# A change to a kernel

A Trainium2 kernel in raw Bass. Each change is traced through the code before it is run; then its result is given, and at the end why.

## The inputs

From the reference program:

~~~python
D_MODEL = 2048
BATCH = 1
SEQ = 256
DEPTH = 1
MEM_LEN = 256
MEM_HEADS = 4
MEM_HEAD_DIM = D_MODEL // MEM_HEADS
SC_W = D_MODEL // 4
SC_K = 3
RW_HEAD_DIM = 64
RW_W = D_MODEL // 4
RW_HEADS = RW_W // RW_HEAD_DIM
RW_LORA_W = 96
RW_LORA_A = 96
RW_LORA_G = 256
RW_DECAY_SCALE = math.exp(-0.5)
RW_LN_EPS = 64e-5
RET_HEADS = 4
RET_DK = 128
RET_DV = 2 * RET_DK
RET_CHUNK = 128
RET_LN_EPS = 1e-5
NSA_HEADS = 8
NSA_KV_HEADS = 2
NSA_DH = 64
NSA_GROUP = NSA_HEADS // NSA_KV_HEADS
CMP_LEN = 32
CMP_STRIDE = 16
CMP_HIDDEN = 256
SEL_BLOCK = 64
SEL_TOP = 16
WINDOW = 512
Q_BLOCK = 128
FFN_DIM = 5632
FFN_K = 3
ROPE_THETA = 10000.0
EPS = 1e-6
N_BRANCH = 4
SC_SIZES = (SC_W, SC_W, SC_W)
RW_SIZES = (RW_W, RW_W, RW_W, RW_LORA_W, RW_LORA_A, RW_LORA_G)
RET_SIZES = (RET_HEADS * RET_DK, RET_HEADS * RET_DK, RET_HEADS * RET_DV, RET_HEADS * RET_DV)
NSA_SIZES = (NSA_HEADS * NSA_DH,) + (NSA_KV_HEADS * NSA_DH,) * 6 + (NSA_HEADS * 3,)
GATE_SIZES = (D_MODEL,) * N_BRANCH
~~~

The reference program's inputs, by name, type and shape:

~~~text
x: float32 [1, 256, 2048]
mem: float32 [1, 256, 2048]
positions: int32 [1, 256]
ln_mix_pre: float32 [1, 2048]
ln_mix_post: float32 [1, 2048]
ln_mem_q: float32 [1, 2048]
ln_mem_kv: float32 [1, 2048]
ln_mem_post: float32 [1, 2048]
ln_ffn_pre: float32 [1, 2048]
ln_ffn_post: float32 [1, 2048]
w_in: float32 [1, 2048, 16088]
sc_conv: float32 [1, 3, 512]
rw_mu: float32 [1, 1984]
rw_w0: float32 [1, 512]
rw_w2: float32 [1, 96, 512]
rw_a0: float32 [1, 512]
rw_a2: float32 [1, 96, 512]
rw_g2: float32 [1, 256, 512]
rw_k_k: float32 [1, 512]
rw_k_a: float32 [1, 512]
rw_r_k: float32 [1, 8, 64]
rw_lnx_g: float32 [1, 512]
rw_lnx_b: float32 [1, 512]
nsa_cmp_pos: float32 [1, 2, 32, 64]
nsa_cmp_w1: float32 [1, 2, 2048, 256]
nsa_cmp_w2: float32 [1, 2, 256, 64]
w_branch: float32 [1, 2560, 2048]
w_out: float32 [1, 2048, 2048]
mem_wq: float32 [1, 2048, 2048]
mem_wkv: float32 [1, 2048, 4096]
mem_wo: float32 [1, 2048, 2048]
ffn_w_up: float32 [1, 2048, 11264]
ffn_conv_w: float32 [1, 3, 11264]
ffn_conv_b: float32 [1, 11264]
ffn_w_down: float32 [1, 5632, 2048]
~~~

## The kernel

This version passes the check below. Parts that the changes do not touch are left out, as marked.

~~~python
import math
from contextlib import ExitStack
import numpy as np
import concourse.bass as bass
from concourse import mybir
D = 2048
T = 256
P = 128
KT = D // P
MEM_HEADS, MEM_DH = 4, 512
RW_TILES, RW_CH = 4, 64
NCH = T // RW_CH
# ... lines 13 to 23 left out
def constant_columns():
# ... lines 25 to 36 left out
    cols["rot64"] = rot
# ... lines 38 to 80 left out
NVEC = sum(c for _, c in VEC)
# ... lines 82 to 99 left out
SCALED = [("shift", 0), ("shift", 1), ("shift", 2), ("shift", 3), ("shift", 4), ("sc", 0), ("sc", 1), ("sc", 2), ("sc", 3),
          ("kv", 0), ("kv", 1), ("q", 0), ("rq", 0), ("rk", 0), ("rg", 0), ("rg", 1)]
SCALED = {key: n + 1 for n, key in enumerate(SCALED)}
# ... lines 103 to 120 left out
def program(nc, A, const_dram, decay_dram, const_at, out):
    f32, i32 = mybir.dt.float32, mybir.dt.int32
    ALU, ACT, AX = mybir.AluOpType, mybir.ActivationFunctionType, mybir.AxisListType
    MUL, ADD, SUB, MAX, MIN = ALU.mult, ALU.add, ALU.subtract, ALU.max, ALU.min
    ctx = ExitStack()
    with ctx:
# ... lines 127 to 129 left out
        def sem(name):
            if name not in sems:
                sems[name] = ctx.enter_context(nc.semaphore(name))
            return sems[name]
        NC = const_dram.shape[1]
        cst = sb("cst", [P, NC])
        vec = sb("vec", [P, NVEC])
# ... lines 137 to 151 left out
        trig = part(20480, 2, 2, T)
# ... lines 153 to 155 left out
        def cc(name):
            a, n = const_at[name]
            return cst[:, a:a + n]
        def vv(name, i=0, n=1, rows=P):
            a, _ = VEC_AT[name]
            return vec[0:rows, a + i:a + i + n]
# ... lines 162 to 166 left out
        sm = ctx.enter_context(nc.psum_tensor("sm", [P, 6, 512], f32))
# ... lines 168 to 182 left out
        qn = slab(23056, 1024, T)
# ... lines 184 to 253 left out
        def bc(ap, n):
            return ap.unsqueeze(1).to_broadcast([ap.shape[0], n, ap.shape[1]])
# ... lines 256 to 263 left out
        def _(sp):
            def load_x(q):
                sp.dma_start(xT[:, 4 * q:4 * q + 4, :], A["xT"][:, 4 * q:4 * q + 4, :]).then_inc(sem(f"x_loaded{q}"), 16)
# ... lines 267 to 279 left out
            load_half(0, 0, A["w_rw"][MIX[0][1]])
            load_half(1, 0, A["w_rw"][MIX[1][1]])
            load_x(1)
            load_x(2)
            load_half(0, 1, A["w_rw"][MIX[0][1]])
            load_half(1, 1, A["w_rw"][MIX[1][1]])
# ... lines 286 to 290 left out
            for n, (what, i) in enumerate(MIX):
# ... lines 292 to 297 left out
                if n >= 2:
                    load(n, A[src][j], one)
                if n == 6:
                    sp.dma_start(posi[:, :], A["positions"].to_broadcast([P, T])).then_inc(sem("pos_loaded"), 16)
                    sp.dma_start(lora[0:96, 0:2, :], A["lora_wa"]).then_inc(sem("lora_loaded"), 16)
                    sp.dma_start(lora[:, 2:4, :], A["lora_g"]).then_inc(sem("lora_loaded"), 16)
                    sp.dma_start(arena[:, 27152:27536], A["w_cmp2"]).then_inc(sem("lora_loaded"), 16)
            for j in range(KT):
                load(M_WOUT + j, A["w_out"][j], one)
                if j == 1:
                    sp.wait_ge(sem("half_used"), 2 * (M_WOUT - 3) + 2)
                    sp.dma_start(memn, A["memT"]).then_inc(sem("mem_loaded"), 16)
                if j == 3:
                    sp.wait_ge(sem("half_used"), 2 * (M_WOUT - 3) + 2)
                    sp.dma_start(res, A["xT"]).then_inc(sem("x_loaded0"), 16)
            for j in range(KT):
                load(M_MK + j, A["w_mk"][j], one)
            for base, name, count in ((M_MV, "w_mv", 4), (M_WQ, "w_q", 4), (M_WO, "w_o", 4), (M_UP, "w_up", 22),
                                      (M_DOWN, "w_dn", 2)):
                loop(base, count, 4, [(lambda i, j=j: A[name][i * 4 + j]) for j in range(4)])
            for j in range(8, 11 * QUADS):
                if j == 12:
                    sp.wait_ge(sem("res_turned"), 16)
                    sp.dma_start(post, A["post"].to_broadcast([P, D])).then_inc(sem("post_loaded"), 16)
                load(M_DOWN + j, A["w_dn"][j], one)
# ... lines 323 to 327 left out
        def _(pe):
# ... lines 329 to 385 left out
            def merged_turned(g):
                pe.wait_ge(sem("merged"), g + 1)
                for k in range(4):
                    for s in range(2):
                        c = k % 2 * T + s * P
                        mm = pe.transpose(sm[:, 4 + k // 2, c:c + P], merged[:, s, (4 * g + k) * P:(4 * g + k + 1) * P],
                                          cc("ident"))
# ... lines 393 to 406 left out
            def compressed_sums():
                for kv in range(2):
                    pe.wait_ge(outd, AT["cmp", 0] + 3 + kv)
                    for t in range(2):
                        for l in range(2):
                            mm = pe.matmul(sm[:, 5, 256 + 60 * kv + 30 * t:286 + 60 * kv + 30 * t],
                                           hidY[kv][:, 256 * l + P * t:256 * l + P * t + P], cc("add30"),
# ... lines 414 to 457 left out
            def go(n, h=0):
                while at_half[0] < 2 * n + h:
                    mix_half(*divmod(at_half[0], 2))
                    at_half[0] += 1
            def sumsq(src, need, first, done, tiles=KT):
                for k in range(tiles):
                    if k % 4 == 0:
                        pe.wait_ge(sem(need), first + k // 4)
                    mm = pe.matmul(sm[:, 5, 0:T], cc("ones128"), src[:, k, :], start=k == 0, stop=k == tiles - 1)
                mm.then_inc(sem(done), 1)
            def per_head(fn):
                for g in range(16):
                    for h in range(2):
                        mm = fn(slice(64 * h, 64 * h + 64), (g + 8 * h) % 16)
# ... lines 472 to 481 left out
            def rw_lora():
# ... lines 483 to 485 left out
                for s in range(2):
                    mm = pe.matmul(sm[:, 5, 256 + s * 24:256 + s * 24 + 24], gsig[96:120, s * P:(s + 1) * P],
                                   cc("ident")[96:120, 96:120], start=True, stop=True)
# ... lines 489 to 504 left out
            def rw_kk():
                pe.wait_ge(sem("rw_kk_sq"), 1)
                for j in range(2):
                    mm = pe.matmul(sm[:, 2 + j, :], cc("ones64"), tmp[:, j * 512:(j + 1) * 512], start=True, stop=True)
                mm.then_inc(sem("rw_kk_mm"), 1)
            def rw_bonus():
                pe.wait_ge(sem("rw_g_out"), 1)
                pe.wait_ge(sem("rw_ready"), 1)
                for j in range(2):
                    mm = pe.matmul(sm[:, j, :], cc("ones64"), Zr[:, j * 512:(j + 1) * 512], start=True, stop=True)
# ... lines 515 to 545 left out
            def four(base, off, fn):
                rows = [slice(64 * h, 64 * h + 64) for h in range(2)]
# ... lines 548 to 579 left out
            def rw_mean():
                pe.wait_ge(sem("rw_y_out"), NCH)
                for j in range(2):
                    mm = pe.matmul(sm[:, j, :], cc("ones64"), Yc[:, j * 512:(j + 1) * 512], start=True, stop=True)
                mm.then_inc(sem("rw_norm_mm"), 1)
            def rw_var():
                pe.wait_ge(sem("rw_ysq"), 1)
                for j in range(2):
                    mm = pe.matmul(sm[:, 2 + j, :], cc("ones64"), Xm[:, j * 512:(j + 1) * 512], start=True, stop=True)
                mm.then_inc(sem("rw_norm_mm"), 1)
            def nsa_dup():
                pe.wait_ge(sem("scaled"), SCALED["kv", 0])
                for kv in range(2):
                    for g in range(2):
                        mm = pe.matmul(sm[:, 4 + kv, g * T:(g + 1) * T], cc(f"dup{g}"), kvr[:, kv, :],
                                       start=True, stop=True)
                mm.then_inc(sem("nsa_dup_mm"), 1)
            def nsa_rot_k():
                pe.wait_ge(sem("scaled"), SCALED["kv", 1])
                pe.wait_ge(sem("nsa_blk"), 2)
                pe.matmul(sm[:, 4, 0:T], cc("rot64"), kvr[:, 2, :], start=True, stop=True)
                mm = pe.matmul(sm[:, 4, T:2 * T], cc("rot64"), kvr[:, 4, :], start=True, stop=True)
                mm.then_inc(sem("nsa_rope_mm"), 1)
            def nsa_dup_k():
                pe.wait_ge(sem("nsa_ready"), 1)
                for b in range(2):
                    for g in range(2):
                        mm = pe.matmul(sm[:, 4 + b, g * T:(g + 1) * T], cc(f"dup{g}"), kvr[:, 2 + 2 * b, :],
                                       start=True, stop=True)
                mm.then_inc(sem("nsa_dupk_mm"), 1)
            def nsa_vtok():
                pe.wait_ge(sem("nsa_kx"), 1)
                for b in range(2):
                    for s in range(2):
                        mm = pe.transpose(sm[:, 4, (2 * b + s) * P:(2 * b + s + 1) * P],
                                          kvr[:, 3 + 2 * b, s * P:(s + 1) * P], cc("ident"))
                mm.then_inc(sem("nsa_vtok_mm"), 1)
            def nsa_cmp_out():
                pe.wait_ge(sem("nsa_hid"), 1)
                pe.wait_ge(sem("nsa_hidV"), 1)
                pe.wait_ge(sem("nsa_vtok"), 1)
                for k in range(2):
                    mm = pe.matmul(sm[:, 4, 0:30], cw2k[:, k, :], hidK[:, k, :], start=k == 0, stop=k == 1)
                mm.then_inc(sem("nsa_cmp_mm"), 1)
                for g in range(2):
                    for k in range(2):
                        mm = pe.matmul(sm[0:64, 5, g * 64:g * 64 + 64],
                                       hidV[:, k, g].rearrange("p h c -> p (h c)"), cw2v[:, k, :],
                                       start=k == 0, stop=k == 1)
                mm.then_inc(sem("nsa_cmp_mm"), 1)
# ... lines 630 to 643 stand in the diff
                        mm = pe.matmul(sm[:, 4, (2 * q + s) * 30:(2 * q + s + 1) * 30], qn[:, q, s * P:(s + 1) * P],
                                       kcx[:, q // 2].rearrange("p h c -> p (h c)"), start=True, stop=True)
                mm.then_inc(sem("nsa_cmps_mm"), 1)
            def nsa_cmp_T():
                pe.wait_ge(sem("nsa_cmp_arg"), 2)
                for q in range(4):
                    for s in range(2):
                        u = 4 * q + 2 * s
                        mm = pe.transpose(sm[0:64, 4 + q // 2, (q % 2) * T + s * P:(q % 2) * T + s * P + P],
                                          pcs[:, u:u + 2].rearrange("p h c -> p (h c)"), cc("ident"))
                mm.then_inc(sem("nsa_cmpT_mm"), 1)
            def unit_scores(u):
                q, b = divmod(u, 2)
                if u:
                    pe.wait_ge(sem("nsa_p"), u)
                else:
                    pe.wait_ge(sem("rw_yc"), 2)
                k = kx[:, b, q // 2]
                pe.matmul(sm[:, 0, 0:256], qn[:, q, 0:P], k[:, :, 0:P], start=True, stop=True)
                pe.matmul(sm[:, 1, :], qn[:, q, P:T], k, start=True, stop=True).then_inc(sem("nsa_s_mm"), 1)
            def unit_T(u):
                pe.wait_ge(sem("nsa_p_scaled"), u + 1)
                if u:
                    pe.wait_ge(sem("nsa_pT"), u)
                for h in range(2):
                    pe.transpose(sm[:, 2, h * T:h * T + P], pu[:, h * P:(h + 1) * P], cc("ident"))
                    pe.transpose(sm[:, 2, h * T + P:h * T + T], pu[:, 256 + h * T:256 + h * T + P], cc("ident"))
                    mm = pe.transpose(sm[:, 3, h * P:(h + 1) * P], pu[:, 256 + h * T + P:256 + h * T + T], cc("ident"))
                mm.then_inc(sem("nsa_T_mm"), 1)
            def unit_pv(u):
                q, b = divmod(u, 2)
                g = q // 2
                if b == 0:
                    if q == 0:
                        pe.wait_ge(sem("nsa_pcT"), 1)
                    if q >= 2:
                        pe.wait_ge(sem("nsa_o"), q - 1)
                pe.wait_ge(sem("nsa_pT"), u + 1)
                for h in range(2):
                    r = slice(64 * h, 64 * h + 64)
# ... lines 684 to 709 left out
            def ret_sum(src, need, val, name):
                pe.wait_ge(sem(need), val)
                for h in range(4):
                    mm = pe.matmul(sm[:, 4 + h // 2, h % 2 * T:h % 2 * T + T], cc("ones128"), src[:, 2 * h, :],
# ... lines 714 to 732 left out
            for t in range(2):
                mm = pe.matmul(sm[:, 5, t * P:t * P + 64], rstd[:, t * P:(t + 1) * P], cc("ident")[:, 0:64],
# ... lines 735 to 767 left out
            go(32)
            rw_level(5)
            go(32, 1)
            rw_level2(5)
            go(33, 1)
            rw_chunk_a(0)
            go(34)
            rw_chunk_b(0)
            go(34, 1)
            rw_chunk_c(0)
            nsa_rot_k()
            go(35)
            rw_chunk_a(1)
            go(35, 1)
            rw_chunk_b(1)
            nsa_dup_k()
            go(36)
            rw_chunk_c(1)
            go(36, 1)
            rw_chunk_a(2)
            nsa_vtok()
            go(37)
            rw_chunk_b(2)
            go(37, 1)
            rw_chunk_c(2)
            go(38)
            rw_chunk_a(3)
            go(38, 1)
            rw_chunk_b(3)
            compressed_sums()
            go(39)
            rw_chunk_c(3)
            go(39, 1)
            nsa_cmp_out()
            go(40)
            rw_mean()
            go(40, 1)
# ... lines 805 to 812 stand in the diff
                go(46 + 3 * u // 2, u % 2)
                if u:
                    unit_pv(u - 1)
                unit_scores(u)
                if u == 0:
                    go(46, 1)
                    nsa_cmp_T()
                go(47 + 3 * u // 2, u % 2)
                unit_T(u)
            go(58)
            unit_pv(7)
            go(61, 1)
            ret_scores()
            go(63)
            ret_out()
            go(66)
            ret_sum(osq, "rv_mean", 1, "ret_mm")
            for g in range(1, GROUPS):
                go(M_GATES + GROUP_CHUNKS * g + 3)
                merged_turned(g - 1)
            go(NMIX)
            prod_out = sem("prod_out")
            one = lambda k, v: v
            def high_products(m, h, at, x, k0, n, dst, start, stop=False):
                pe.wait_ge(sem("hi_done"), at(2, 2 * m + h + 1))
                w = wsplit[(2 * m + h) % 4]
                for k in range(n):
                    mm = pe.matmul(dst, w[:, 0, k, :], x[:, k0 + k, :], start=start and k == 0,
                                   stop=stop and k == n - 1, skip_group_check=True)
                return mm
            def low_products(m, h, at, x, k0, n, dst, stop):
                pe.wait_ge(lo_done, at(2, 2 * m + h + 1))
                w = wsplit[(2 * m + h) % 4]
                for k in range(n):
                    mm = pe.matmul(dst[:, T:2 * T], w[:, 1, k, :], x[:, k0 + k, 0:T], start=False,
                                   stop=stop and k == n - 1, skip_group_check=True)
                return mm
# ... lines 850 to 891 left out
            def y_norm(value):
                pe.wait_ge(sem("y_acc"), value)
                pe.matmul(sm[:, 5, 0:T], cc("ones128"), acc, start=True, stop=True).then_inc(sem("norm_mm"), 1)
# ... lines 895 to 940 left out
            def turned(h):
                pe.wait_ge(sem("ma_pn"), h + 1)
                for m in range(2):
                    for s in range(2):
                        mm = pe.transpose(sm[:, 2, m * T + s * P:m * T + (s + 1) * P], pm[:, s, m * P:(m + 1) * P],
                                          cc("ident"))
# ... lines 947 to 973 left out
            pe.matmul(sm[:, 5, 0:T], cc("ones128"), acc, start=True, stop=False)
            pe.wait_ge(sem("last_sq"), 1)
            pe.matmul(sm[:, 5, 0:T], cc("ones128"), sq[:, 1, :], start=False, stop=True).then_inc(sem("norm_mm"), 1)
# ... lines 977 to 986 left out
            for q in range(4):
# ... lines 988 to 1001 left out
                for k in range(4 * q, 4 * q + 4):
                    mm = pe.matmul(sm[:, 5, 0:T], cc("ones128"), msq[:, k, :], start=k == 0, stop=k == 15)
# ... lines 1004 to 1014 left out
                    pe.wait_ge(sem("g_split"), k0 + 2)
                if c == 0 and h == 0:
                    n = 1 if s == FIRST else 2
                    if quad == 0:
                        pe.wait_ge(prod_out, R_DOWN - 2 + n)
                    else:
                        pe.wait_ge(sem("y_out"), 2 * (quad - 1) + n)
                pe.wait_ge(lo_done, 2 * m + h + 1)
                for j in range(2):
                    x = g[:, k + j, s * P:(s + 1) * P]
                    pe.matmul(bank[:, s, :], x, w[:, 0, j, :], start=k0 + j == 0, stop=False, skip_group_check=True)
                    pe.matmul(bank[:, s, :], x, w[:, 1, j, :], start=False, stop=False, skip_group_check=True)
                    mm = pe.matmul(bank[:, s, :], g[:, k + j, T + s * P:T + (s + 1) * P], w[:, 0, j, :], start=False,
                                   stop=k0 + j == FT - 1, skip_group_check=True)
                if s != FIRST:
                    mm.then_inc(half_used, 1)
                elif c == 10 and h == 1:
                    mm.then_inc(sem("y_mm"), 1)
            for quad in range(QUADS):
                for c in range(11):
                    if quad == QUADS - 1 and c >= 9:
                        continue
                    order = [(0, FIRST), (0, 1 - FIRST), (1, FIRST), (1, 1 - FIRST)]
                    if c in (0, 10):
                        order = [(0, FIRST), (1, FIRST), (0, 1 - FIRST), (1, 1 - FIRST)]
                    for h, s in order:
                        down_half(quad, c, h, s)
                    if quad == 0 and c == 0:
                        for s in range(2):
                            mm = pe.matmul(sm[:, 5, s * P:s * P + 64], root5[:, s * P:(s + 1) * P], cc("ident")[:, 0:64],
                                           start=True, stop=True)
                        mm.then_inc(sem("res_T_mm"), 1)
            for s in (FIRST, 1 - FIRST):
                for c in (9, 10):
                    for h in range(2):
                        down_half(QUADS - 1, c, h, s)
        @block.scalar
# ... lines 1052 to 1058 stand in the diff
                act.activation(rstd[:, :], sm[:, 5, 0:T], ACT.Sqrt, bias=small[:, 391:392], scale=1.0 / D) \
                   .then_inc(sem("norm_std"), 1)
            act.wait_ge(sem("eps_set"), 1)
            act.activation(small[:, 392:393], small[:, 391:392], ACT.Sqrt)
            act.wait_ge(sem("gains_loaded"), 16)
            half_loaded, half_used = [sem(f"half_loaded{i}") for i in range(4)], sem("half_used")
            one = lambda k, v: v
            def high(m, h, at, n=8):
                act.wait_ge(half_loaded[2 * (m % 2) + h], at(8, 16 * (m // 2 + 1)))
                if m >= 2:
                    act.wait_ge(half_used, at(2, 2 * m + h - 3))
                act.activation(wsplit[(2 * m + h) % 4][:, 0, 0:n, :], raw[:, m % 2, h, 0:n, :], cp)                    .then_inc(sem("hi_done"), 1)
            def x_high(q):
                act.wait_ge(sem(f"x_loaded{q}"), 16)
                for k in range(4 * q, 4 * q + 4):
                    act.activation(H[:, k, 0:T], xT[:, k, :], cp, scale=vv("ln_mix_pre", k)).then_inc(sem("hsplit_high"), 1)
# ... lines 1075 to 1090 stand in the diff
                if what in ("rv", "br", "cmp") or what == "gate" and i % 4 < 3:
                    return
                act.wait_ge(half_used, 2 * n + 2)
                if what == "gate":
                    g, unit = i // 16, i // 4 % 4
                    if g == 0 and unit == 3:
                        act.wait_ge(sem("obr_split"), 1)
                    elif unit == 0:
                        act.wait_ge(sem("merged"), g)
                    for s in range(2):
                        z = bank[:, s, :] if unit == 0 else sm[:, 2 * unit - 2 + s, :]
                        act.activation(gts[:, unit, s, :], z, ACT.Sigmoid, scale=rcol[:, s:s + 1]) \
                           .then_inc(sem("gate_out"), 1)
                    return
                act.activation(cross[:, n % 2, :], bank[:, n % 2, T:2 * T], cp).then_inc(sem("mix_cross"), 1)
            at_half = [0]
            def go(n, h=0):
                while at_half[0] < 2 * n + h:
                    k, z = divmod(at_half[0], 2)
                    at_half[0] += 1
                    if z == 0:
                        if k:
                            high(k + 1, 1, one)
                    else:
                        high(k + 2, 0, one)
                        mix_cross(k)
            def trig_sin():
                act.wait_ge(sem("trig_arg"), 1)
                act.activation(trig[:, :, :, :], trig[:, :, :, :], ACT.Sin).then_inc(sem("trig_ready"), 1)
            def rw_kk():
                act.wait_ge(sem("rw_mixed"), 1)
                for i in range(4):
                    mm = act.activation(s4(kk)[:, i, :], s4(Zk)[:, i, :], cp, scale=vv("rw_k_k", i))
                mm.then_inc(sem("rw_kk"), 1)
            def rw_kk_norm():
                act.wait_ge(sem("rw_kk_mm"), 1)
                act.activation(bonus, sm[:, 2:4, :].rearrange("p b t -> p (b t)"), ACT.Sqrt) \
                   .then_inc(sem("rw_kk"), 1)
            def rw_lora_in():
                act.wait_ge(sem("scaled"), SCALED["shift", 3])
# ... lines 1131 to 1180 left out
            def nsa_kx():
                act.wait_ge(sem("zeroed"), 5)
                act.wait_ge(sem("nsa_dupk_mm"), 1)
                for h in range(2):
                    r = slice(64 * h, 64 * h + 64)
# ... lines 1186 to 1191 left out
            def nsa_vcx():
                act.wait_ge(sem("zeroed"), 9)
                act.wait_ge(sem("nsa_cmp_mm"), 2)
                for h in range(2):
                    r = slice(32 * h, 32 * h + 32)
# ... lines 1197 to 1221 left out
                if u:
                    act.wait_ge(sem("nsa_T_mm"), u)
                for h in range(2):
                    act.activation(pu[:, h * P:(h + 1) * P], sm[:, 0, h * P:(h + 1) * P], ACT.Exp,
                                   bias=unb[:, h:h + 1], scale=NSA_SCALE, accum_out=usum[:, h:h + 1])
                for h in range(2):
                    mm = act.activation(pu[:, 256 + h * T:256 + (h + 1) * T], sm[:, 1, h * T:(h + 1) * T], ACT.Exp,
                                        bias=unb[:, 2 + h:3 + h], scale=NSA_SCALE, accum_out=usum[:, 2 + h:3 + h])
                mm.then_inc(sem("nsa_p"), 1)
            def unit_pT(u):
                act.wait_ge(sem("nsa_T_mm"), u + 1)
                if u:
                    act.wait_ge(sem("nsa_pv_mm"), u)
                act.activation(pT[:, 0:512], sm[:, 2, :], cp)
                act.activation(pT[:, 512:768], sm[:, 3, 0:256], cp).then_inc(sem("nsa_pT"), 1)
                if u % 2 == 0 and u:
                    unit_o(u // 2 - 1)
            def unit_o(q):
                act.wait_ge(sem("nsa_pv_mm"), 2 * q + 2)
                act.activation(obr_nsa[:, q, :], sm[:, 4 + q % 2, 0:T], cp).then_inc(sem("nsa_o"), 1)
            def obr_high(src, n, x, name, need):
                act.wait_ge(sem(name), need)
                act.activation(X2[:, x:x + n, 0:T], src, cp).then_inc(sem("obr_high"), 1)
            def ret_o():
                act.wait_ge(sem("ret_mm"), 2)
                act.activation(oc.rearrange("p i t -> p (i t)"), sm[:, 0:4, :].rearrange("p b t -> p (b t)"), cp) \
                   .then_inc(sem("ret_scalar"), 1)
            def ret_sq():
                act.wait_ge(sem("ret_scalar"), 1)
                act.activation(osq, oc, ACT.Square).then_inc(sem("ret_scalar"), 1)
            def ret_std():
                act.wait_ge(sem("ret_vector"), 2)
                act.activation(rstd4, rstd4, ACT.Sqrt).then_inc(sem("ret_scalar"), 1)
            def rg_silu():
                act.wait_ge(sem("scaled"), SCALED["rg", 1])
                act.activation(rg, rg, ACT.Silu).then_inc(sem("rg_silu"), 1)
            def merged_high(g):
# ... lines 1259 to 1268 stand in the diff
            rw_kk()
            go(8)
            rw_kk_norm()
            go(15)
            act.wait_ge(sem("rstd_ready"), 2)
            rw_lora_in()
            go(16)
            rw_sigmoids()
            go(17)
            rw_zg()
            go(17, 1)
            rw_exps()
            go(18, 1)
            rw_gout()
            trig_sin()
            go(24)
            rw_v_out()
            go(25)
            rw_c_out()
            go(32)
            blk_high(0)
            go(33, 1)
            blk_high(1)
            rw_rhs_out(0)
            go(34, 1)
            rw_y_out(0)
            go(35)
            rw_rhs_out(1)
            go(36)
            nsa_kx()
            rw_y_out(1)
            go(36, 1)
            rw_rhs_out(2)
            go(37)
            nsa_vt()
            go(37, 1)
# ... lines 1305 to 1455 left out
            def ffn_group(i, first, g, head):
                def inner_high(p):
                    act.wait_ge(sem("ffn_product"), i * PAIR_STEP + (2 * first + p + 1))
                    gt = slice(p, p + 1) if head else bass.ds(i * PAIR_STEP + p, 1)
                    act.activation(g[:, gt, 0:T], gtmp.unsqueeze(1), cp).then_inc(sem("g_high"), 1)
                at = lambda k, v: i * (2 * PAIR_STEP * k) + v
                def last_tap(p, s):
                    j = 4 * first + 2 * p + s
                    col = lambda w: vec[:, w + j:w + j + 1] if head else vec[:, bass.ds(i * (2 * PAIR_STEP) + (w + j), 1)]
# ... lines 1465 to 1541 left out
        def _(pool):
            count = [0]
            def link(ins):
                count[0] += 1
                ins.then_inc(sem("pool_step"), 1)
                pool.wait_ge(sem("pool_step"), count[0])
# ... lines 1548 to 1554 left out
            def difference(m):
                a, b, rows, last = SHIFTS[m]
                pool.wait_ge(sem("scaled"), SCALED["shift", m])
# ... lines 1558 to 1573 left out
            def short_conv(i):
                b, c, x, t = [scb[:, i % 2, s, :] for s in range(3)] + [sct]
                w = [vv("sc_conv", 4 * j + i) for j in range(3)]
                pool.wait_ge(sem("scaled"), SCALED["sc", i])
# ... lines 1578 to 1630 left out
            def ffn_products(i, first, g, head):
                for p in range(PAIR_STEP):
# ... lines 1633 to 1638 left out
                    gt = slice(p, p + 1) if head else bass.ds(i * PAIR_STEP + p, 1)
# ... lines 1640 to 1647 left out
        def _(dve):
            count = [0]
            def link(ins):
                count[0] += 1
                ins.then_inc(sem("dve_step"), 1)
                dve.wait_ge(sem("dve_step"), count[0])
# ... lines 1654 to 1656 left out
            stt, tt, ts = dve.scalar_tensor_tensor, dve.tensor_tensor, dve.tensor_scalar
# ... lines 1658 to 1660 left out
            def scaled_quarter(dst, src, q, name, done, n):
                for k in range(4 * q, 4 * q + 4):
                    mm = stt(dst[:, k, :], src[:, k, :], vv(name, k), rstd[:, :], MUL, MUL)
# ... lines 1664 to 1669 left out
            def token_shift(m):
                a, b, rows, _ = SHIFTS[m]
                dve.wait_ge(sem("rw_diff"), m + 1)
                for i in range(a, b):
                    mm = stt(Z[0:rows, i, :], Z[0:rows, i, :], vv("rw_mu", i, rows=rows), zp[0:rows, i, 1:257], MUL, ADD)
                mm.then_inc(sem("rw_mixed"), 1)
            def evict(n):
# ... lines 1677 to 1709 left out
                elif what == "q":
                    d = qn[:, i, :]
# ... lines 1712 to 1741 left out
            def go(n, h=0):
                while at_half[0] < 2 * n + h:
                    k, z = divmod(at_half[0], 2)
                    at_half[0] += 1
                    if z == 0:
                        if k:
                            low(k + 1, 1, one)
                    else:
                        if k == AT["rv", 3]:
                            evict(k)
                            low(k + 2, 0, one)
                        else:
                            if k == AT["rv", 7]:
                                first_values(1)
                            low(k + 2, 0, one)
                            evict(k)
            def added(q):
                dve.wait_ge(sem("x_sq"), q + 1)
                link(tt(sq0[:, 0:4, :], sq0[:, 0:4, :], sq0[:, 4 * q:4 * q + 4, :], ADD))
            def x_low(q):
                for k in range(4 * q, 4 * q + 4):
                    dve.wait_ge(sem("hsplit_high"), k + 1)
                    mm = stt(H[:, k, T:2 * T], xT[:, k, :], vv("ln_mix_pre", k), H[:, k, 0:T].bitcast(f32), MUL, SUB)
                mm.then_inc(sem("hsplit_low"), 1)
            def scaled(key, last, x, n):
                dve.wait_ge(sem("chunk_out"), AT[last] + 1)
                tt(x, x, bc(rstd[0:x.shape[0], :], n), MUL).then_inc(sem("scaled"), 1)
            def scaled_shift(m):
                a, b, _, last = SHIFTS[m]
                if m == 3:
                    dve.wait_ge(sem("chunk_out"), AT[last] + 1)
                    tt(zp[0:96, 12, 1:257], zp[0:96, 12, 1:257], rstd[0:96, :], MUL)
                    tt(zp[0:120, 13, 1:257], zp[0:120, 13, 1:257], rstd[0:120, :], MUL).then_inc(sem("scaled"), 1)
                else:
                    scaled("shift", last, zp[:, a:b, 1:257], b - a)
            dve.wait_ge(sem("gains_loaded"), 16)
            x_low(0)
            low(0, 0, one)
            x_low(1)
            x_low(2)
            low(1, 0, one)
# ... lines 1783 to 1793 stand in the diff
            go(4)
            dve.wait_ge(sem("norm_std"), 1)
            mark(dve.reciprocal(rstd[:, :], rstd[:, :]), "rstd_ready", 1)
            scaled_shift(0)
            go(5)
            token_shift(0)
            def reciprocals(x, i, n=1):
                for k in range(i, i + n):
                    mm = dve.reciprocal(x[:, k * T:(k + 1) * T], x[:, k * T:(k + 1) * T])
                return mm
            go(8)
            scaled_shift(1)
            go(8, 1)
            dve.wait_ge(sem("rw_kk"), 2)
            link(ts(bonus, bonus, 1e-12, None, MAX))
            reciprocals(bonus, 0)
            go(9)
            token_shift(1)
            reciprocals(bonus, 1)
            go(9, 1)
            reciprocals(bonus, 2)
            go(10)
            link(reciprocals(bonus, 3))
            go(10, 1)
            mark(tt(kk, kk, bonus, MUL), "rw_cum", 1)
            tf = trig[:, :, :, :].rearrange("p a b t -> p (a b t)")
            kf = kmul.rearrange("p a b t -> p (a b t)")
            go(11)
            dve.wait_ge(sem("rstd_turned"), 1)
            dve.tensor_copy(rcol, sm[:, 5, 0:2 * P].rearrange("p (s t) -> p s t", s=2)[:, :, 0]).then_inc(sem("rstd_ready"), 1)
            dve.wait_ge(sem("pos_loaded"), 16)
            dve.wait_ge(sem("consts_loaded"), 16)
            link(dve.tensor_copy(posf[:, :], posi[:, :]))
            ts(trig[:, 0], bc(posf[:, :], 2), cc("inv_ret"), None, MUL)
            go(11, 1)
            link(ts(trig[:, 1], bc(posf[:, :], 2), cc("inv_nsa"), None, MUL))
            go(12)
            ts(kmul[:, :, 0], trig[:, :, 0], 1 / (2 * math.pi), 0.25, MUL, ADD)
            link(ts(kmul[:, :, 1], trig[:, :, 1], 1 / (2 * math.pi), None, MUL))
# ... lines 1833 to 1841 left out
            link(stt(tf, kf, -TWO_PI[0], tf, MUL, ADD))
# ... lines 1843 to 1845 left out
            link(stt(tf, kf, -TWO_PI[1], tf, MUL, ADD))
            go(15, 1)
            link(stt(tf, kf, -TWO_PI[2], tf, MUL, ADD))
# ... lines 1849 to 1865 left out
            mark(stt(Zk, tmp, 1.0, Zk, ADD, MUL), "rw_cum", 4)
# ... lines 1867 to 1872 left out
            for i in range(4):
                mm = stt(s4(Zr)[:, i, :], s4(Zr)[:, i, :], vv("rw_r_k", i), s4(Zk)[:, i, :], MUL, MUL)
# ... lines 1875 to 1877 left out
            scaled("sc", ("sc", 2), scb[:, 0], 3)
# ... lines 1879 to 1885 left out
            def masked(dst, src, name):
                return tt(g16(dst), src, bc(cc(name), 16), MUL)
# ... lines 1888 to 1892 left out
            stt(g16(M1), quarter[:, :, 1, :], -1.0, bc(cc("incl"), 16), MUL, MUL)
# ... lines 1894 to 1896 left out
            tt(g16(Xm), bc(cc("eye64"), 16), g16(P1), SUB)
            scaled("sc", ("sc", 5), scb[:, 1], 3)
# ... lines 1899 to 1907 left out
            mark(tt(g16(Zm), bc(cc("eye64"), 16), g16(Zm), SUB), "rw_x_ready", 1)
# ... lines 1909 to 1911 left out
            scaled("sc", ("sc", 8), scb[:, 0], 3)
# ... lines 1913 to 1922 left out
            def nsa_blocks(kv):
                dve.wait_ge(sem("nsa_dup_mm"), 1)
                src = sm[:, 4 + kv, :].rearrange("p (g c l o) -> p g c l o", g=2, l=8, o=2)
                for o in range(2):
                    r = slice(64 * o, 64 * o + 64)
# ... lines 1928 to 1933 left out
                mm.then_inc(sem("nsa_blk"), 1)
            def blk_low(kv):
                dve.wait_ge(sem("blk_high"), kv + 1)
                tt(blk_parts[kv][:, :, 1, :], blk_sum[:, kv], blk_parts[kv][:, :, 0, :].bitcast(f32), SUB).then_inc(sem("blk_low"), 1)
            def u_out(c):
                dve.wait_ge(sem("rw_u_mm"), c + 1)
                dve.tensor_copy(q2(U), sm[:, 2:4, 0:128]).then_inc(sem("rw_u_out"), 1)
            q2 = lambda a: a.rearrange("p (b t) -> p b t", b=2)
            wc = WC.rearrange("p (i c) -> p i c", c=4)
            def state(c):
                dve.wait_ge(sem("rw_ds_mm"), c + 1)
                dve.wait_ge(sem("rw_y_mm"), c + 1)
                if c:
                    link(tt(q2(S0), q2(S0), sm[:, 2:4, 128:256], ADD))
                else:
                    link(dve.tensor_copy(q2(S0), sm[:, 2:4, 128:256]))
                s = S0.rearrange("p (i v) -> p i v", v=64)
                mark(tt(s, s, bl(wc[:, :, c], 64), MUL), "rw_state", c + 1)
            def rope_k():
                dve.wait_ge(sem("nsa_rope_mm"), 1)
                t = P1[:, 0:512].rearrange("p (a t) -> p a t", t=T)
                tt(t, sm[:, 4, :].rearrange("p (a t) -> p a t", t=T), bc(trig[:, 1, 1, :], 2), MUL)
                k = kvr.rearrange("p (a b) t -> p a b t", b=2)[:, 1:3, 0, :]
                link(tt(k, k, bc(trig[:, 1, 0, :], 2), MUL))
                mark(tt(k, k, t, ADD), "nsa_ready", 1)
            def kc_out():
                dve.wait_ge(sem("nsa_cmp_mm"), 1)
                mark(dve.tensor_copy(kc0, sm[:, 4, 0:30]), "nsa_ready", 2)
            def at_end(a):
                e = trig[:, 1, a, :].rearrange("p (c l) -> p c l", l=16)[:, 1:16, 15]
                return bc(e, 2)
            def kc_rope():
                dve.wait_ge(sem("nsa_rope_mm"), 2)
                two = lambda a: a.rearrange("p (g c) -> p g c", g=2)
                tt(two(krt), two(sm[:, 4, 64:94]), at_end(1), MUL)
                link(tt(two(kcr), two(kc0), at_end(0), MUL))
                link(tt(kcr, kcr, krt, ADD))
# ... lines 1971 to 1979 stand in the diff
            def cmp_arg():
                dve.wait_ge(sem("nsa_cmps_mm"), 1)
                src = sm[:, 4, 0:240].rearrange("p (q s h c) -> p q s h c", q=4, s=2, h=2)
                for s in range(2):
                    for h in range(2):
                        mm = tt(e5[:, :, s, h, :], src[:, :, s, h, :], bc(cc("cmp_neg")[:, 15 * s:15 * s + 15], 4), ADD)
                link(mm)
                link(dve.tensor_reduce(cmx, esc, AX.X, MAX))
                mark(tt(esc, esc, bl(cmx, 15), SUB), "nsa_cmp_arg", 1)
            def cmp_p():
                dve.wait_ge(sem("nsa_cmp_e"), 1)
                for s in range(2):
                    for h in range(2):
                        mm = tt(e5[:, :, s, h, :], e5[:, :, s, h, :], bc(cc("cmp_seen")[:, 15 * s:15 * s + 15], 4), MUL)
                link(mm)
                link(dve.tensor_reduce(csum, esc, AX.X, ADD))
                link(ts(csum, csum, 1e-30, None, MAX))
                link(dve.reciprocal(csum, csum))
                c4 = csum.rearrange("p (q s h) -> p q s h", q=4, s=2)
                g = gtok.rearrange("p s (q h b) -> p s q h b", h=2, b=3)
                for s in range(2):
                    mm = tt(c4[:, :, s, :], c4[:, :, s, :], g[:, s, :, :, 0], MUL)
                link(mm)
                dve.wait_ge(sem("pcs_zeroed"), 1)
                mark(tt(pcs[:, :, 0:15], esc, bl(csum, 15), MUL), "nsa_cmp_arg", 2)
            def unit_max(u):
                dve.wait_ge(sem("nsa_s_mm"), u + 1)
                two = lambda a: a.rearrange("p (h t) -> p h t", h=2)
                t0, t1 = two(sm[:, 0, 0:256]), two(sm[:, 1, :])
                tt(t0, t0, bc(cc("causal"), 2), ADD)
                link(tt(t1[:, :, P:T], t1[:, :, P:T], bc(cc("causal"), 2), ADD))
                dve.tensor_reduce(umax[:, 0:2], t0, AX.X, MAX)
                link(dve.tensor_reduce(umax[:, 2:4], t1, AX.X, MAX))
                mark(ts(unb, umax, -NSA_SCALE, None, MUL), "nsa_max", u + 1)
            def unit_scale(u):
                q, b = divmod(u, 2)
                dve.wait_ge(sem("nsa_p"), u + 1)
# ... lines 2017 to 2032 left out
            scaled("sc", ("sc", 11), scb[:, 1], 3)
# ... lines 2034 to 2038 left out
            scaled("kv", ("kv", 1), kvr[:, 0:2, :], 2)
# ... lines 2040 to 2054 left out
            scaled("kv", ("kv", 5), kvr[:, 2:6, :], 4)
# ... lines 2056 to 2074 left out
            mark(stt(Yc, flat2(0), -1.0 / 64, Yc, MUL, ADD), "rw_yc", 1)
# ... lines 2076 to 2080 left out
            scaled("q", ("q", 3), qn, 4)
# ... lines 2082 to 2106 left out
            for u in range(8):
# ... lines 2108 to 2114 left out
                if u == 4:
                    scaled("rq", ("rq", 3), rqk[:, 0:4, :], 4)
                elif u == 6:
                    scaled("rk", ("rk", 3), rqk[:, 4:8, :], 4)
            go(58)
            dve.wait_ge(sem("scaled"), SCALED["rk", 0])
            tt(rt1[:, 0:4, :], rqk[:, 0:4, :], bc(trig[:, 0, 0, :], 4), MUL)
# ... lines 2122 to 2127 left out
            tt(rt1[:, 4:8, :], rqk[:, 4:8, :], bc(trig[:, 0, 0, :], 4), MUL)
            go(59, 1)
            stt(rt2[0:64], rqk[64:128], -1.0, bc(trig[64:128, 0, 1, :], 8), MUL, MUL)
            go(60)
            link(tt(rt2[64:128], rqk[0:64], bc(trig[0:64, 0, 1, :], 8), MUL))
# ... lines 2133 to 2137 left out
            scaled("rg", ("rg", 3), rg[:, 0:4, :], 4)
# ... lines 2139 to 2150 left out
            scaled("rg", ("rg", 7), rg[:, 4:8, :], 4)
# ... lines 2152 to 2183 left out
            def ma_low(h):
                s = slice(4 * h, 4 * h + 4)
# ... lines 2186 to 2193 left out
            def low_quarter(dst, src, q, need, first, done):
                s = slice(4 * q, 4 * q + 4)
# ... lines 2196 to 2203 left out
            def y_scaled(q, y, post):
                for k in range(4 * q, 4 * q + 4):
                    mm = stt(y[:, k, :], y[:, k, :], vv(post, k), rstd[:, :], MUL, MUL)
# ... lines 2207 to 2272 left out
            def res_rooted(k, n=4):
                link(tt(res[:, k:k + n, :], res[:, k:k + n, :], bc(root5, n), MUL))
# ... lines 2275 to 2277 left out
            def res_low(k, n=4):
                for k in range(k, k + n):
                    dve.wait_ge(sem("res_high"), k + 1)
                    mm = stt(X1[:, k, T:2 * T], res[:, k, :], vv("ln_ffn_pre", k), X1[:, k, 0:T].bitcast(f32), MUL, SUB)
# ... lines 2282 to 2297 left out
            link(stt(eps5, root5, EPS, root5, MUL, MUL))
            res_low(12)
            w0, w1 = [VEC_AT["ffn_conv_w"][0] + 88 * j for j in range(2)]
            def ffn_group(i, first, head):
# ... lines 2302 to 2304 left out
                def scaled(m, s):
                    dve.wait_ge(sem("prod_out"), at(1, m - R_OFF + 1))
                    tt(rawu[:, s, :], rawu[:, s, :], rstd[:, :], MUL).then_inc(sem("ffn_scaled"), 1)
                def taps(p, s):
                    j = 4 * first + 2 * p + s
                    u, r = ub[:, p % 2, s, :], rawu[:, s, :]
                    col = lambda w: vec[:, w + j:w + j + 1] if head else vec[:, bass.ds(i * (2 * PAIR_STEP) + (w + j), 1)]
                    dve.wait_ge(sem("ffn_scaled"), at(1, j + 1))
                    dve.wait_ge(sem("ffn_last_tap"), at(1, j + 1))
                    stt(u[:, 1:T], r[:, 0:T - 1], col(w1), u[:, 1:T], MUL, ADD).then_inc(sem("ffn_tap"), 1)
                    dve.wait_ge(sem("ffn_tap"), at(2, 2 * j + 1))
                    stt(u[:, 2:T], r[:, 0:T - 2], col(w0), u[:, 2:T], MUL, ADD).then_inc(sem("ffn_tap"), 1)
                    dve.wait_ge(sem("ffn_tap"), at(2, 2 * j + 2))
                for p in range(PAIR_STEP):
# ... lines 2319 to 2321 left out
                    if head and p == 0:
# ... lines 2323 to 2326 left out
                        mark(stt(rstd[:, :], sm[:, 5, 0:T], 1.0 / D, eps5, MUL, ADD), "norm_var", 1)
                        dve.wait_ge(sem("norm_std"), 6)
                        link(dve.reciprocal(rstd[:, :], rstd[:, :]))
                        scaled(m, 0)
                        scaled(m + 1, 1)
# ... lines 2332 to 2335 left out
                    scaled(m, 0)
# ... lines 2337 to 2340 left out
                    scaled(m + 1, 1)
# ... lines 2342 to 2365 left out
            def out_piece(n):
                s, a, w = PIECES[n]
                stt(yw[:, s, a:a + w], yw[:, s, a:a + w], ymean[:, s:s + 1], resT[:, s, a:a + w], MUL, ADD) \
# ... lines 2369 to 2404 left out
def layout(x):
# ... lines 2406 to 2447 left out
    a["vec"] = np.concatenate([parts[n] for n, _ in VEC], 1)
    return {k: np.ascontiguousarray(v) for k, v in a.items()}
def kernel(**inputs):
# ... lines 2451 to 2457 left out
    A = {k: nc.dram_tensor("in_" + k, v.shape, mybir.dt.from_np(v.dtype), kind="ExternalInput").ap()
         for k, v in arrays.items()}
    out = nc.dram_tensor("out", (P, 2, D), mybir.dt.float32, kind="ExternalOutput").ap()
    program(nc, A, A["constants"], A["decay"], const_at, out)
# ... lines 2462 to 2464 left out
~~~

## The check

Each version is built for the chip and then run in the instruction-level simulator with its race detector on. The run must end, and the outputs must be finite and agree with the reference within bounds. A version can fail by a data race, a semaphore race, a deadlock, NaN or inf, wrong values, a read of memory that it has not written, or a refusal by the build. The simulator fills memory that was never written with NaN and refuses most reads of bytes that still belong to an earlier tile. The race detector takes semaphore waits and drains, with what follows from them, as order. Queue order serves between TensorE's matmuls and transposes, except in the row-tile case below; on another engine it does not order a compute instruction's write after an earlier compute instruction's read, whatever the distance. It also counts as data races, when nothing orders them, two engines on one PSUM bank and 32-partition quadrant, reads included; two matmuls from different row tiles of one tiling mode into one bank and quadrant; and two Pool instructions in which different Q7 cores both read or both write the same 16 partitions, the cores being counted from each operand's start partition. A wait on an engine's compute instruction covers its earlier compute instructions. Most reads of SBUF or PSUM bytes last written under another tensor's name are refused, padding included.

## Change 1, to the kernel above

~~~diff
--- before.py
+++ after.py
@@ -630,14 +630,8 @@
             def nsa_rot_kc():
                 pe.wait_ge(sem("nsa_ready"), 2)
                 pe.matmul(sm[:, 4, 64:94], cc("rot64"), kc0, start=True, stop=True).then_inc(sem("nsa_rope_mm"), 1)
-            def nsa_rot_q():
-                pe.wait_ge(sem("scaled"), SCALED["q", 0])
-                pe.wait_ge(sem("nsa_ready"), 3)
+            def nsa_cmp_scores():
                 pe.wait_ge(sem("nsa_vcx"), 1)
-                for j in range(2):
-                    mm = pe.matmul(sm[:, 4 + j, :], cc("rot64"), qn[:, 2 * j:2 * j + 2, :], start=True, stop=True)
-                mm.then_inc(sem("nsa_rope_mm"), 1)
-            def nsa_cmp_scores():
                 pe.wait_ge(sem("nsa_ready"), 4)
                 for q in range(4):
                     for s in range(2):
@@ -805,8 +799,6 @@
             nsa_rot_kc()
             go(41)
             rw_var()
-            go(42, 1)
-            nsa_rot_q()
             go(44)
             nsa_cmp_scores()
             for u in range(8):
@@ -1052,7 +1044,7 @@
         def _(act):
             outd = sem("chunk_out")
             act.sem_inc(sem("prod_out"), 2)
-            act.dma_start(vec[:, 0:16], A["vec"][:, 0:16]).then_inc(sem("gains_loaded"), 16)
+            act.dma_start(vec[:, :], A["vec"]).then_inc(sem("gains_loaded"), 16)
             cp, idt = ACT.Copy, ACT.Identity
             def std(k):
                 act.wait_ge(sem("norm_mm"), k)
@@ -1075,16 +1067,14 @@
             x_high(0)
             high(0, 0, one)
             high(1, 0, one)
-            act.dma_start(vec[:, 16:], A["vec"][:, 16:]).then_inc(sem("gains_loaded"), 16)
             x_high(1)
             x_high(2)
             high(0, 1, one)
             high(1, 1, one)
             x_high(3)
-            def x_square(q):
+            for q in range(4):
                 act.activation(sq0[:, 4 * q:4 * q + 4, :], xT[:, 4 * q:4 * q + 4, :], ACT.Square) \
                    .then_inc(sem("x_sq"), 1)
-            x_square(0)
             act.dma_start(cst[:, :], const_dram).then_inc(sem("consts_loaded"), 16)
             def mix_cross(n):
                 what, i = MIX[n]
@@ -1259,10 +1249,6 @@
                 act.wait_ge(sem("merged_T"), g + 1)
                 act.activation(X1[:, 4 * g:4 * g + 4, 0:T], sm[:, 4:6, :].rearrange("p b (k t) -> p (b k) t", t=T), cp) \
                    .then_inc(sem("stream_high"), 1)
-            for q in range(1, 4):
-                go((q + 1) // 2, (q + 1) % 2)
-                x_square(q)
-            act.wait_ge(sem("gains_loaded"), 32)
             go(4)
             std(1)
             go(6)
@@ -1783,11 +1769,9 @@
             x_low(3)
             low(0, 1, one)
             low(1, 1, one)
+            go(2)
             for q in range(1, 4):
-                go((q + 3) // 2, (q + 3) % 2)
                 added(q)
-            dve.wait_ge(sem("gains_loaded"), 32)
-            go(3, 1)
             link(tt(sq0[:, 0:2, :], sq0[:, 0:2, :], sq0[:, 2:4, :], ADD))
             dve.wait_ge(sem("eps_set"), 2)
             mark(tt(sq0[:, 0:1, :], sq0[:, 0:1, :], sq0[:, 1:2, :], ADD), "x_sum", 1)
@@ -1971,9 +1955,13 @@
                 dve.tensor_copy(kcx[0:64, :, 0, :], two(kcr)[0:64])
                 dve.tensor_copy(kcx[64:128, :, 1, :], two(kcr)[64:128]).then_inc(sem("nsa_ready"), 1)
             def rope_q():
-                dve.wait_ge(sem("nsa_rope_mm"), 3)
+                dve.wait_ge(sem("scaled"), SCALED["q", 0])
                 t = s4(scr)
-                tt(t, sm[:, 4:6, :].rearrange("p b (i t) -> p (b i) t", t=T), bc(trig[:, 1, 1, :], 4), MUL)
+                for r in range(0, P, 64):
+                    a, b = slice(r, r + 32), slice(r + 32, r + 64)
+                    stt(t[a], qn[b], -1.0, bc(trig[b, 1, 1, :], 4), MUL, MUL)
+                    mm = tt(t[b], qn[a], bc(trig[a, 1, 1, :], 4), MUL)
+                link(mm)
                 link(tt(qn, qn, bc(trig[:, 1, 0, :], 4), MUL))
                 mark(tt(qn, qn, t, ADD), "nsa_ready", 4)
             e5 = esc.rearrange("p (q s h) c -> p q s h c", q=4, s=2)
~~~

### Trace

1. The hunks, in order.
 - PE: `nsa_rot_q` goes, with its `scaled`, `nsa_ready` 3 and `nsa_vcx` waits, two matmuls into banks 4 and 5, and the third `nsa_rope_mm` increment. `nsa_cmp_scores` takes over `nsa_vcx` 1.
 - PE: `go(42, 1)` and its call go.
 - ACT: one DMA loads all of `vec`; `gains_loaded` now peaks at 16. The second DMA and the wait for 32 go.
 - ACT: the four squares into `sq0` run together before the constants DMA; the interleaved `go` calls go.
 - DVE: `go(2)`, then the three `added` calls; the wait for 32 and `go(3, 1)` go.
 - DVE: `rope_q` builds the rotated `qn` itself in `scr`.

2. `nsa_rope_mm`. Is any wait left above its new total? `nsa_rot_k` gives 1 and `nsa_rot_kc` gives 2. `rope_k` waits 1, `kc_rope` waits 2, and the wait for 3 is deleted with the producer. The counts agree.

3. Banks 4 and 5. Does `nsa_cmp_scores` now overwrite bank 4, columns 0 to 239, while someone reads it? The last printed readers are `kc_out` (columns 0:30) and `kc_rope` (64:94), both on DVE. The latter's final instruction raises `nsa_ready` to 3. PE waits `nsa_ready` 4, which cannot be reached without that increment, and the two reads lie before it. `nsa_vcx` on ACT reads the second compressed product; the wait `pe.wait_ge(sem("nsa_vcx"), 1)` remains, now in `nsa_cmp_scores`. `cmp_arg` reads bank 4 only after `nsa_cmps_mm`. No cross-engine overlap appears.

4. Deleted `go(42, 1)`. Could PE skip mixing work? `go` loops `while at_half[0] < 2 * n + h`, so `go(44)` does the halves that `go(42, 1)` would have done, in the same order. Nothing is lost. PE no longer stops between them for `scaled`, so one PE to DVE dependency is gone and no new cycle arises there.

5. `rope_q` wait. `SCALED["q", 0]`: shift takes 1 to 5, sc 6 to 9, kv 10 and 11, so q is 12. The increment is `scaled("q", ("q", 3), qn, 4)` on DVE itself. Is it earlier on DVE than `rope_q`? In the passing code `rope_q` waited for a PE matmul that waited for 12, so `rope_q` standing earlier would have hung; its place is not changed. All increments of `scaled` printed are on DVE, with 12 waited for exactly, and the wait makes `qn` complete before it is read.

6. `rope_q` operands, first trip `r = 0`: `a` is 0:32, `b` is 32:64. `stt(t[a], qn[b], -1.0, bc(trig[b, 1, 1, :], 4), MUL, MUL)` has inputs both starting at 32 and output at 0; shapes are [32, 4, 256]. `tt(t[b], qn[a], bc(trig[a, 1, 1, :], 4), MUL)` has both inputs starting at 0 and output at 32. Second trip `r = 64`: inputs 96 and 96 to output 64, then 64 and 64 to output 96. Two SBUF inputs starting in different quadrants are what the Trainium skill's VectorE page warns of; each pair here shares a quadrant, so that hang cannot arise. Output quadrant differing from input quadrant only holds the instruction. All 128 partitions of `t` get written: 0:32, 32:64, 64:96, 96:128.

7. Order inside `rope_q`. The four instructions read `qn` and write disjoint parts of `t`. `link(mm)` waits on the last, which covers the earlier three. Only then does `link(tt(qn, qn, ...))` overwrite `qn`, and `mark(tt(qn, qn, t, ADD), "nsa_ready", 4)` follows another link. Reads before the write and writes before the read are both ordered.

8. Values. The removed product used `cc("rot64")` and multiplied by sine at the output partition. The new one negates the upper 32 rows into the lower and multiplies by sine at the source partition. Is that the same? It needs half-split rotation within 64 and sine equal at p and p + 32. The definitions of `rot64` and `inv_nsa` are left out. The retention rope in the same kernel is written the same way with halves of 64: `stt(rt2[0:64], rqk[64:128], -1.0, bc(trig[64:128, 0, 1, :], 8), MUL, MUL)`, without a separate sign in the sine. The form is consistent; the constant itself stays unseen.

9. `scr` and lost ordering. Before, the wait for `nsa_rope_mm` 3 put the `scr` write behind PE up to `nsa_rot_q` and behind ACT's `nsa_vcx`. Could some engine still be reading bytes under `scr`? `scaled("q", ...)` waits `chunk_out` past ("q", 3), which depends on that chunk's PE matmuls, and queue order puts earlier PE work behind it. DVE's own instructions before `scaled` are covered by the wait for 12. What remains uncovered includes any DVE reads between `scaled` and `rope_q`. The layout of `scr` and lines 2082 to 2106 are left out, so this cannot be settled; no printed line shows a clash.

10. Readers of `qn` on PE. `nsa_cmp_scores` waits `nsa_ready` 4; `unit_scores` comes later on PE. `nsa_rot_q` was the only early reader, so the write-after-read hazard on `qn` vanishes with it.

11. `vec`. ACT's wait for 16 precedes `x_high`; DVE's precedes `x_low(0)`. With one DMA, 16 means all of `vec` has landed, as the Trainium skill's DMA page has it for the full increment. Both printed waits for 32 are deleted. Pool's `short_conv` reads `sc_conv` after `scaled`, which follows DVE's wait. A wait for 32 in a left-out line would hang, but none is printed.

12. Squares. `x_high(3)` waits `x_loaded3` before the loop, so every `xT` quarter is present. Trips write `sq0` 0:4, 4:8, 8:12, 12:16, with `x_sq` at 1 to 4. Nothing printed uses `sq0` earlier. They wait on nothing, so moving them ahead of ACT's first `go` adds no cycle.

13. DVE sum. `go(2)` evicts chunks 0 and 1, needing `mix_cross(0)` and `mix_cross(1)`, which ACT reaches in its `go(4)` before `std(1)`. Then `added(1)`, `added(2)`, `added(3)` wait `x_sq` 2, 3, 4, each linked. The folds 4 to 2 to 1 follow, and `x_sum` is raised before `go(4)`. Previously it came after `go(3, 1)`, so it is only earlier. `eps_set` 2 is needed as before; its producer is left out. ACT's `std(1)` waits for the norm matmul fed by `x_sum`, and DVE no longer needs ACT beyond chunk 1 first. No cycle forms.

14. Weighing. No printed line breaks. The riskiest new access is the cross-partition write into `t` from `qn`, closed by `dve.wait_ge(sem("scaled"), SCALED["q", 0])` before it and `link(mm)` after. What remains is the unseen aliasing of `scr` (a race) and the unseen rope constants (values). The forecast is a pass.

Verdict before the run: it passes the check (chance of passing: 84 in 100).

### Result

The version passed the check.

## Why change 1 passed

A near version failed with a data race:

~~~text
RaceCondition: Single-core race (core 0)
WRITE(part10_58) without proper synchronization with prior op READ(part10_58) which is DVE instruction #283, but this WRITE is only synchronized with DVE instructions through #277.
Prior Instruction I-15475 : DVE TensorScalarPtr wait:S[scaled]>=12 out=[dt.float32@part10_58_set+15376:[[27600, 32], [1, 1024]]] in=[dt.float32@part10_58_set+906256:[[27600, 32], [1, 1024]], -1, dt.float32@part7_55_set+33536:[[1024, 32], [0, 4], [1, 256]]] op0=AluOpType.mult reverse0=False op1=AluOpType.mult reverse1=False apply_transpose=False is_tensor_scalar_addr=False is_scalar_tensor_tensor=True is_tensor_tensor_scan=False negate_second_output=False 
[cut]
~~~

From that version to this one:

~~~diff
--- before.py
+++ after.py
@@ -1961,5 +1961,6 @@
                     a, b = slice(r, r + 32), slice(r + 32, r + 64)
                     stt(t[a], qn[b], -1.0, bc(trig[b, 1, 1, :], 4), MUL, MUL)
-                    tt(t[b], qn[a], bc(trig[a, 1, 1, :], 4), MUL)
+                    mm = tt(t[b], qn[a], bc(trig[a, 1, 1, :], 4), MUL)
+                link(mm)
                 link(tt(qn, qn, bc(trig[:, 1, 0, :], 4), MUL))
                 mark(tt(qn, qn, t, ADD), "nsa_ready", 4)
~~~

The easiest place to break is `rope_q`. Its four new instructions read `qn` on DVE, and `link(tt(qn, qn, bc(trig[:, 1, 0, :], 4), MUL))` then overwrites `qn` in place. In the old code the rotation's read of `qn` was PE's, in `nsa_rot_q`. DVE's wait for `nsa_rope_mm` 3 put that read before the overwrite, while DVE's old first `tt` read only PSUM and `trig`. Moving the reads to DVE makes a write after a read on one queue, and by the check's stated rule queue order does not order that on DVE.

`link(mm)` closes it: it waits on the last of the four, which covers the other three.

The near version has no such line. Its message names the read: DVE #283 waits `scaled` >= 12 and reads offset 906256. That is 32 * 27600 + 23056, so it is `qn` at partition 32, the first trip's `stt(t[a], qn[b], ...)`. The write was ordered only through #277. The writing instruction is cut from the message; it is likely the in-place `tt` on `qn`. The later read of `t` was already covered by the link on that `tt`.

On a chip. No chip run of this version is shown, and a pass in the simulator leaves that open.

The trace in hindsight. The forecast was right. Step 7 decided it: "`link(mm)` waits on the last, which covers the earlier three" is the very line the near version lacks. Step 5's count of 12 matches `S[scaled]>=12` in the message, and step 6's start of 32 for the first read matches the address.

One sentence of step 6 is false: "Output quadrant differing from input quadrant only holds the instruction." By the Trainium skill's VectorE page an instruction is held when an input or the output starts in another quadrant than the last read from, or the last write to, that memory, not when its output and input quadrants differ; the verdict does not rest on it.

Steps 8 and 9 rested on left-out lines: the `rot64` and `inv_nsa` constants, and the layout of `scr` with its other users. The pass settles both for the check: the values agree within its bounds, and no clash on `scr` was reported.

To carry over. When a rotation moves from PE to in-place DVE arithmetic, check that the new DVE reads are waited on before the same buffer is overwritten, since this check does not take DVE queue order as ordering a write after an earlier read.
